# A change to a kernel

A Trainium2 kernel in raw Bass. Each change is traced through the code before it is run; then its result is given, and at the end why.

## The inputs

From the reference program:

~~~python
D_MODEL = 1024
BATCH = 1
SEQ = 256
DEPTH = 1
DEC_BATCH = 1
DEC_SEQ = 512
PAST_LEN = 128
POOL_WINDOWS = (2, 4, 8, 16)
N_POOL_GROUPS = 4
POOL_GROUP_DIM = D_MODEL // 8
POOL_DIM = N_POOL_GROUPS * POOL_GROUP_DIM
N_ATT_HEADS = 8
ATT_HEAD_DIM = D_MODEL // (2 * N_ATT_HEADS)
ATT_V_DIM = 2 * ATT_HEAD_DIM
ATT_DIM = N_ATT_HEADS * ATT_V_DIM
QKV_DIM = 3 * ATT_DIM
IN_DIM = POOL_DIM + QKV_DIM
ROPE_THETA = 10000.0
Q_BLOCK = 128
N_BRANCHES = 2
PEER_HEADS = 8
PEER_KEYS = 128
PEER_EXPERTS = PEER_KEYS * PEER_KEYS
PEER_TOPK = 16
PEER_KEY_DIM = 128
PEER_HALF = PEER_KEY_DIM // 2
TOKEN_CHUNK = 128
NORM_EPS = 1e-6
kernel_name = "hybrid_pool_diffattn_peer_encoder"
_drawn_inputs = setup_inputs
def setup_inputs(seed: int = 0) -> dict:
    key = jax.random.key(seed)
    ks = jax.random.split(key, 32)
    f32 = jnp.float32
    nrm = lambda k, shape, s: jax.random.normal(k, shape, dtype=f32) * s
    L, D = DEPTH, D_MODEL
    return {
        "x_prompt": nrm(ks[0], (BATCH, SEQ, D), 1.0),
        "x_sample": nrm(ks[1], (DEC_BATCH, DEC_SEQ, D), 1.0),
        "c_prompt": nrm(ks[2], (BATCH, D), 1.0),
        "c_sample": nrm(ks[3], (DEC_BATCH, D), 1.0),
        "w_ada": nrm(ks[4], (L, D, 6 * D), D ** -0.5),
        "b_ada": nrm(ks[5], (L, 6 * D), 0.02),
        "g_norm1": 1.0 + nrm(ks[6], (L, D), 0.02),
        "w_in": nrm(ks[7], (L, D, IN_DIM), D ** -0.5),
        "pool_w": nrm(ks[8], (L, N_POOL_GROUPS, POOL_GROUP_DIM, POOL_GROUP_DIM), POOL_GROUP_DIM ** -0.5),
        "pool_scale": 1.0 + nrm(ks[9], (L, POOL_DIM), 0.1),
        "w_pool_out": nrm(ks[10], (L, POOL_DIM, D), POOL_DIM ** -0.5),
        "lam_q1": nrm(ks[11], (L, ATT_HEAD_DIM), 0.1),
        "lam_k1": nrm(ks[12], (L, ATT_HEAD_DIM), 0.1),
        "lam_q2": nrm(ks[13], (L, ATT_HEAD_DIM), 0.1),
        "lam_k2": nrm(ks[14], (L, ATT_HEAD_DIM), 0.1),
        "g_sub": 1.0 + nrm(ks[15], (L, ATT_V_DIM), 0.02),
        "w_att_out": nrm(ks[16], (L, ATT_DIM, D), ATT_DIM ** -0.5),
        "w_gate": nrm(ks[17], (L, D, N_BRANCHES * D), D ** -0.5),
        "b_gate": nrm(ks[18], (L, N_BRANCHES * D), 0.02),
        "w_out": nrm(ks[19], (L, D, D), D ** -0.5),
        "g_norm2": 1.0 + nrm(ks[20], (L, D), 0.02),
        "w_peer_q": nrm(ks[21], (L, D, PEER_HEADS * PEER_KEY_DIM), D ** -0.5),
        "peer_keys": nrm(ks[22], (L, PEER_HEADS, 2, PEER_KEYS, PEER_HALF), PEER_HALF ** -0.5),
        "peer_u": nrm(ks[23], (L, PEER_EXPERTS, D), D ** -0.5),
        "peer_v": nrm(ks[24], (L, PEER_EXPERTS, D), PEER_HEADS ** -0.5),
        "g_final": 1.0 + nrm(ks[25], (D,), 0.02),
    }
def setup_inputs(seed=0):
    import zlib
    import numpy as np
    out = dict(_drawn_inputs(seed))
    spreads = {}
    factors = {'g_norm1': 3.728,
     'lam_k1': 3.525,
     'lam_q2': 3.7,
     'lam_k2': 4.762,
     'g_sub': 15.879,
     'b_gate': 7.79,
     'g_norm2': 9.541,
     'g_final': 7.405}
    for name, (base, spread) in spreads.items():
        noise = np.random.default_rng([zlib.crc32(name.encode()), seed]).standard_normal(out[name].shape)
        drawn = base * np.exp(spread * noise) if base else spread * noise
        out[name] = __import__('jax').numpy.asarray(drawn.astype(out[name].dtype))
    for name, factor in factors.items():
        out[name] = (out[name] * factor).astype(out[name].dtype)
    return out
~~~

## The kernel

This version passes the check below. Parts that the changes do not touch are left out, as marked.

~~~python
from contextlib import ExitStack
import numpy as np
import concourse.bass as bass
from concourse import mybir
F32 = mybir.dt.float32
F32R = mybir.dt.float32r
U32 = mybir.dt.uint32
ALU = mybir.AluOpType
ACT = mybir.ActivationFunctionType
AX = mybir.AxisListType
P = 128
D = 1024
KC = D // P
HEADS = 8
HALF = 64
TOPK = 16
SEQS = (256, 512)
# ... lines 18 to 27 left out
SEARCH_BODIES = 5
CROWDED = 29
# ... lines 30 to 46 left out
C_ID, C_ONE, C_ROT, C_IOTA, C_EDGE, C_N = 0, 128, 256, 384, 512, 512 + 4 * 16
V_G1, V_G2, V_BADA, V_BGATE, V_PSC, V_GSUB, V_LAM, V_N = 0, 8, 16, 64, 80, 84, 85, 85 + 4 * 64
def after(eng, sem, n):
    if isinstance(n, int) and n <= 0:
        return
    eng.wait_ge(sem, n)
def build(nc, consts, params, rope, keys, pool_w, g_final, x_t, weights, c_rows, table, rows_in, outs):
    with ExitStack() as ctx:
        def sb(name, shape, dt=F32):
            return ctx.enter_context(nc.sbuf_tensor(name, shape, dt))
        def sem(name):
            return ctx.enter_context(nc.semaphore(name))
# ... lines 59 to 61 left out
        x1_dram = scratch("x1_scratch", blocks, P, D)
        xg_dram = scratch("xg_scratch", 2, P, D)
        score_dram = scratch("score_scratch", blocks * HEADS, P, 2 * P)
        gt2_dram = scratch("gt2_scratch", 2, P, D)
# ... lines 66 to 69 left out
        iota = cst[:, C_IOTA:C_IOTA + P]
# ... lines 71 to 83 left out
        gsum = sb("gsum", [P, 16])
        pick_e, pick_g = sb("pick_e", [P, SLOTS], U32), sb("pick_g", [P, SLOTS])
        fin = sb("fin", [P, 16])
# ... lines 87 to 89 left out
        f_x1b, f_yb = sb("f_x1b", [P, 4, D]), sb("f_yb", [P, 4, D])
        trunk_memory = ExitStack()
        def trunk_sb(name, shape, dt=F32):
            return trunk_memory.enter_context(nc.sbuf_tensor(name, shape, dt))
# ... lines 94 to 139 left out
        place[0] = base_topk + KC * SMAX
        sc = lay(2, 4 * 2 * P)
        x1tok = lay(2, D)
        gt2row = lay(D)
# ... lines 144 to 155 stand in the diff
        hot1, hot2, hot2g = (hot_memory.enter_context(nc.sbuf_tensor(n, [P, 2, 4, P], F32))
                             for n in ("hot1", "hot2", "hot2g"))
        hot_memory.close()
        c_hi, c_lo = sb("c_hi", [P, 2, SMAX], F32R), sb("c_lo", [P, 2, SMAX], F32R)
# ... lines 160 to 162 left out
        late = whole(staged[:])[:, 0:5 * D].rearrange("p (x n) -> p x n", x=5)
        f_gf, f_gt2, f_x1a = late[:, 0, :], (late[:, 1, :], late[:, 2, :]), late[:, 3:5, :]
        dot, cf = small[:, 8:12], small[:, 12:16]
        sums, var = fin[:, 0:6], fin[:, 8:14]
        ps = ctx.enter_context(nc.psum_tensor("ps", [P, 8, 512], F32))
# ... lines 168 to 176 left out
        scaled, n_rounded, n_split = sem("scaled"), sem("n_rounded"), sem("n_split")
# ... lines 178 to 193 left out
        x1_turned, x1_copied, x1_stored = sem("x1_turned"), sem("x1_copied"), [sem("x1_stored0"), sem("x1_stored1")]
# ... lines 195 to 202 left out
        shifted, exped, sel_ready, sel_turned, sel_copied, expert_ready = (
            sem("shifted"), sem("exped"), sem("sel_ready"), sem("sel_turned"), sem("sel_copied"), sem("expert_ready"))
        hot1_ready, hot2_ready, hot2g_ready = sem("hot1_ready"), sem("hot2_ready"), sem("hot2g_ready")
        g_done, g_copied = sem("g_done"), sem("g_copied")
        picked = sem("picked")
        gates_stored = [sem("gates_stored0"), sem("gates_stored1")]
        raw_in = [sem("raw_in%d" % i) for i in range(4)]
        hi_ready, lo_ready, tile_done = sem("hi_ready"), sem("lo_ready"), sem("tile_done")
# ... lines 211 to 218 left out
        fin_in, x1b_in, y_ready, y_squared, y_var, y_rstd, y_final, y_stored = (
            sem("fin_in"), sem("x1b_in"), sem("y_ready"), sem("y_squared"), sem("y_var"),
# ... lines 221 to 223 left out
        def all_done(eng):
            n = phases[id(eng)] = phases.get(id(eng), 0) + 1
            eng.drain()
            eng.sem_inc(phase, 1)
# ... lines 228 to 233 left out
        def load_scores(eng, early, s):
            after(eng, score_free, s if early else s + 15)
            u, slot = (s, 0) if early else (s + 16, s % 2)
            eng.dma_start(score_in[:, slot].rearrange("p a n -> p (a n)"),
# ... lines 238 to 249 stand in the diff
            if k < 4 * CROWDED:
                return (k - 4 * SEARCH_BODIES,)
            return tuple(range(96 + 4 * (k - 4 * CROWDED), 100 + 4 * (k - 4 * CROWDED)))
        def search_of(k):
            if k < 4 * SEARCH_BODIES - 2:
                return k // 2, (0, 1) if k % 2 == 0 else (2, 3)
            if k < 4 * SEARCH_BODIES or k // 4 + 4 > 31:
# ... lines 257 to 262 left out
        qbase = [0, HEADS * SEQS[0] // P]
        tbase = [0, SEQS[0] // P]
        @block.sync
        def _(sp):
# ... lines 267 to 272 stand in the diff
                return weights[bass.ds(u, 1)].rearrange("a p n -> (a p) n")
            for u in range(ADA_RING):
                load_unit(weights[u], u)
            for g, S in enumerate(SEQS):
# ... lines 277 to 312 left out
                for tb in range(S // P):
                    sp.wait_ge(x1_copied, tbase[g] + tb + 1)
                    sp.dma_start(x1_dram[tbase[g] + tb], x1tok[:, tb % 2, :]).then_inc(x1_stored[tb % 2], 16)
                if g + 1 < len(SEQS):
                    sp.wait_ge(x1_copied, tbase[g] + S // P)
                    sp.wait_ge(scaled, 2 * KC)
# ... lines 319 to 321 left out
                sp.dma_start(gt2_dram[g], gt2row).then_inc(gt2_stored, 16)
                for h in range(HEADS):
                    sp.wait_ge(keyed_copied, 8 * g + h + 1)
                    dst = score_dram.rearrange("(t h) p n -> h p t n", h=HEADS)[h, :, tbase[g]:tbase[g] + S // P, :]
# ... lines 326 to 333 left out
                        sp.dma_start(xg_dram[x], xg_row[:, x, :]).then_inc(xg_stored, 16)
                for j in range(2):
                    sp.wait_ge(x1_stored[j], 16 * (tbase[g] + S // P) // 2)
                    sp.wait_ge(scores_stored[j], 64 * (g + 1))
# ... lines 338 to 348 stand in the diff
            def load_gates(i, half):
                after(sp, coef_ready, 4 * i - 4)
                src = gate_dram[:, :, bass.ds(4 * i, 4), :]
                sp.dma_start(gate_in[:, half].rearrange("p q j s -> p q (j s)"),
                             src.rearrange("q p j s -> p q (j s)")).then_inc(gate_loaded[half], 16)
            def load_act(i, t):
                after(sp, c_lo_ready, 4 * i + (t - 3))
# ... lines 356 to 363 stand in the diff
                sp.dma_start(x_tok[:, x, :], xg_dram[x]).then_inc(x_in, 16)
            for k in range(P):
                i, t = k // 4, k % 4
                load_tile(k + 4)
                if t == 0 and 0 < i < SEARCH_BODIES:
                    load_scores(sp, False, 2 * i + 1)
                if t == 2 and i < SEARCH_BODIES - 1:
                    load_scores(sp, False, 2 * i + 2)
                if t == 0 and SEARCH_BODIES <= i < 27:
                    load_scores(sp, False, i + 5)
                if k == P - 1:
# ... lines 375 to 391 stand in the diff
                    sp.wait_ge(lo_ready, K - 3)
                    sp.dma_start(raw[:, t, :], table[bass.ds(4 * i + (t + 4), 1), :, D:2 * D].rearrange("a p n -> (a p) n")
                                 ).then_inc(raw_in[t], 16)
                    load_act(i + 1, t)
# ... lines 396 to 406 stand in the diff
                for half in range(2):
                    i = 2 * ii + half
                    for t in range(4):
                        step(i, t, half)
# ... lines 411 to 416 stand in the diff
                sp.wait_ge(y_final, 3 + j)
                sp.dma_start(outs[1][0, j * P:(j + 1) * P, :], f_yb[:, j, :]).then_inc(y_stored, 16)
            sp.wait_ge(y_stored, 96)
        @block.tensor
        def _(pe):
            mm = nc.tensor.matmul
            pe.wait_ge(consts_in, 32)
            for g, S in enumerate(SEQS):
# ... lines 425 to 463 left out
                after(pe, keyed_copied, 8 * g)
# ... lines 465 to 494 left out
                def head(h, par_, do_proj, do_att):
# ... lines 496 to 522 left out
                    def project(x, i, bank, free_sem=None, free_n=0, part=(0, 1)):
                        after(pe, free_sem, free_n)
# ... lines 525 to 676 left out
                pe.wait_ge(x1_copied, tbase[g] + B)
# ... lines 678 to 719 left out
            def score(k, t):
                pe.wait_ge(lo_ready, k + 1)
# ... lines 722 to 727 left out
            def combine(k, t, start=False, stop=False):
                pe.wait_ge(lo_ready, k + (P + 1))
# ... lines 730 to 743 left out
            def gate_step(s, parity, taken):
                pe.wait_ge(sel_copied, taken)
                pe.wait_ge(hot1_ready, s + 1)
                pe.wait_ge(hot2g_ready, s + 1)
# ... lines 748 to 751 left out
                last.then_inc(g_done, 1)
# ... lines 753 to 792 left out
        def _(act):
            A = nc.scalar.activation
            act.wait_ge(consts_in, 32)
            act.wait_ge(c_in, 16)
            for x in range(2):
                A(sigm[:, 4 * x:4 * x + 4], c_row[:, 4 * x:4 * x + 4], ACT.Sigmoid).then_inc(c_sigmoid, 1)
            act.wait_ge(lam_dot, 1)
            A(small[:, 2:4], small[:, 0:2], ACT.Exp).then_inc(lam_exp, 1)
            for g, S in enumerate(SEQS):
                B = S // P
                nsq = 2 * KC * g
                def squares(n0):
                    for c in range(KC):
                        if c >= 2:
                            act.wait_ge(sq_summed, n0 + c - 1)
                        A(sq[:, c % 2, 0:S], hbuf[:, c, 0:S], ACT.Square).then_inc(sq_ready, 1)
# ... lines 809 to 811 left out
                if g == 0:
                    act.wait_ge(var_ready, 1)
                    A(rstd[:, 0:S], rstd[:, 0:S], ACT.Sqrt).then_inc(rstd_ready, 1)
# ... lines 815 to 818 left out
                if g:
                    act.wait_ge(var_ready, 2 * g + 1)
                    A(rstd[:, 0:S], rstd[:, 0:S], ACT.Sqrt).then_inc(rstd_ready, 1)
                def shift(n, dst, c):
                    act.wait_ge(scaled, KC * (2 * g + n) + c + 1)
# ... lines 824 to 826 left out
                def split_weights(j, u, i, later=0):
                    act.wait_ge(unit_in[u % 2], 16 * later + 16 * (u // 2 + 1))
                    o = (u % 2) * UNIT + i * TILE
                    nc.scalar.copy(w_hi[:, j, :], ring[:, o:o + TILE]).then_inc(w_hi_ready, 1)
                if g == 0:
                    for c in range(KC):
                        act.wait_ge(scaled, c + 1)
                        A(n_plain[c], hbuf[:, c, 0:S], ACT.Identity, bias=mod[:, c, 0:1]).then_inc(n_shifted, 1)
# ... lines 835 to 838 left out
                for c in range(4):
                    act.wait_ge(p_done, 4 * g + c + 1)
                    nc.scalar.copy(pbuf[:, c, PAD:PAD + S], ps[:, c % 2, 0:S]).then_inc(p_copied, 1)
# ... lines 842 to 845 left out
                def root_variance(x):
                    half = ovar[:, x * HEADS // 2:(x + 1) * HEADS // 2, 0:S]
                    act.wait_ge(o_var, 8 * g + (x + 1) * HEADS // 2)
                    A(half, half, ACT.Sqrt).then_inc(o_rstd, 1)
# ... lines 850 to 856 left out
                def head(h, par_, do_proj, do_att):
# ... lines 858 to 862 left out
                    def expo(j):
# ... lines 864 to 866 left out
                        for m in range(2):
                            last = A(expd[:, pe_, m, 0:S], score_bank(j, m), ACT.Exp,
                                     bias=small[:, 4 + 2 * pe_ + m:5 + 2 * pe_ + m], scale=HALF ** -0.5,
# ... lines 870 to 877 left out
                    def raw_out(x, i, bank):
                        act.wait_ge(proj[x], hg + 1)
                        if x == "v":
                            after(act, v_turned, hg)
                            nc.scalar.copy(vh[:, 0, 0:S], ps[:, bank, 0:S]).then_inc(vt_copied, 1)
                        else:
                            after(act, roped[x], hg)
                            nc.scalar.copy(qkraw[:, i, 0:S], ps[:, bank, 0:S]).then_inc(copied[x], 1)
                    def mix_out(c):
                        act.wait_ge(mix_done, 4 * g + c + 1)
                        A(pdif[:, c, 0:S], ps[:, 7, 0:S], ACT.Copy,
                          scale=par[:, V_PSC + c:V_PSC + c + 1]).then_inc(mix_copied, 1)
# ... lines 890 to 902 left out
                    if do_att:
# ... lines 904 to 910 left out
                        nc.scalar.copy(vh[:, 1, 0:S], ps[:, 7 - 2 * two, 0:S]).then_inc(copied["v"], 1)
# ... lines 912 to 950 left out
                    if do_att:
                        act.wait_ge(pv_done, hg)
                        after(act, o_summed, hg - 1)
                        A(sq[:, 0, 0:S], ps[:, 1, 0:S], ACT.Square).then_inc(o_squared, 1)
# ... lines 955 to 957 left out
                        nc.scalar.copy(dst, ps[:, 1, 0:S]).then_inc(o_copied, 1)
# ... lines 959 to 975 left out
                def round_z(c):
                    act.wait_ge(z_ready, 8 * g + c + 1)
                    nc.scalar.copy(n_hi[:, c, 0:S], zbuf[:, c, 0:S]).then_inc(z_rounded, 1)
                for c in range(KC):
# ... lines 980 to 988 left out
                    for m in range(2):
                        last = A(expd[:, c % 2, m, 0:S], ps[:, zbanks[c % 2][m], 0:S], ACT.Sigmoid,
                                 bias=par[:, V_BGATE + 8 * m + c:V_BGATE + 8 * m + c + 1])
# ... lines 992 to 1005 left out
                def x1_out(t):
                    act.wait_ge(x1_turned, tbase[g] + t + 1)
                    if t >= 2:
                        act.wait_ge(x1_stored[t % 2], 16 * ((tbase[g] + t) // 2))
                    nc.scalar.copy(x1tok[:, t % 2, :].rearrange("p (a n) -> p a n", a=2),
                                   ps[:, 6:8, :]).then_inc(x1_copied, 1)
                act.wait_ge(var_ready, 2 * g + 2)
                A(rstd[:, 0:S], rstd[:, 0:S], ACT.Sqrt).then_inc(rstd_ready, 1)
                for c in range(KC + g):
# ... lines 1015 to 1018 left out
                    if g and c:
                        act.wait_ge(norm_done, KC * g + c)
                        nc.scalar.copy(n_hi[:, c - 1, 0:S], obuf[:, c - 1, 0:S]).then_inc(h2_rounded, 1)
                act.wait_ge(gt2_done, g + 1)
                nc.scalar.copy(gt2row.rearrange("p (a n) -> p a n", a=2), ps[:, 6:8, :]).then_inc(gt2_copied, 1)
                for h in range(HEADS + 1):
                    if h < HEADS:
# ... lines 1026 to 1028 left out
                        nc.scalar.copy(qh[:, h % 2, 0:S], ps[:, h % 2, 0:S]).then_inc(pq_copied, 1)
                        if g and h < HEADS - 3:
                            late_weights(KC + 3 + h)
                    if g == 0 and h in (4, 6):
                        x = h // 2 - 2
                        act.wait_ge(xg_turned, x + 1)
                        nc.scalar.copy(xg_row[:, x, :].rearrange("p (a n) -> p a n", a=2), ps[:, 6:8, :]
                                       ).then_inc(xg_copied, 1)
                    if h:
# ... lines 1038 to 1042 left out
                        nc.scalar.copy(sc[:, m % 2, 0:2 * S].rearrange("p (a n) -> p a n", n=512),
                                       ps[:, bank:bank + S // 256, :]).then_inc(keyed_copied, 1)
            copy = nc.scalar.copy
            def split_tile(i, t):
                after(act, raw_in[t % 4], 16 * i + 16 * (t // 4 + 1))
                after(act, tile_done, 4 * i + (t - 1))
                copy(t_hi[:, t % 2, :], raw[:, t % 4, :]).then_inc(hi_ready, 1)
            def gelu(k):
                act.wait_ge(tile_done, k + 1)
                after(act, act_stored[k % 4], 16 * (k // 4))
                A(act_out[:, k % 4, :], ps[:, k % 2, :], ACT.Gelu).then_inc(gelu_done, 1)
            def split_coef(k, t):
                act.wait_ge(coef_ready, k + 1)
# ... lines 1056 to 1066 stand in the diff
                if s % 8 == 0 and Q >= 2:
                    act.wait_ge(gates_stored[Q % 2], 16 * (Q // 2))
                act.wait_ge(g_done, s + 1)
                copy(staged[:, Q % 2, :, col:col + 4],
# ... lines 1071 to 1074 left out
            def exp_block(b0, nb, n):
                act.wait_ge(shifted, n)
                v = sel[:, 2, b0 * P:(b0 + nb) * P]
                A(v, v, ACT.Exp).then_inc(exped, 1)
# ... lines 1079 to 1086 stand in the diff
                A(dot[:, t:t + 1], dot[:, t:t + 1], ACT.Gelu)
                act.drain()
                A(cf[:, t:t + 1], dot[:, t:t + 1], ACT.Copy, scale=pick_g[:, bass.ds(j, 1)]).then_inc(cf_ready, 1)
            exp_block(0, 2, 1)
            all_done(act)
            split_tile(0, 0)
            for k in range(P):
                stage, t = (k // 4 - SEARCH_BODIES) // 8 + 1, k % 4
# ... lines 1095 to 1100 stand in the diff
                    scale_hot(s)
                    if s:
# ... lines 1103 to 1111 stand in the diff
            gelu(P - 1)
            split_coef(0, 0)
            def square(x, src):
                act.wait_ge(y_ready, x + 1)
                A(f_x1a[:, x, :] if x < 2 else f_x1b[:, x - 2, :], src, ACT.Square, accum_out=sums[:, x:x + 1]).then_inc(y_squared, 1)
            def root(x):
                act.wait_ge(y_var, x + 1)
                A(var[:, x:x + 1], var[:, x:x + 1], ACT.Sqrt).then_inc(y_rstd, 1)
            def turn(i, t, static=None, last=False):
                if not (last and t == 3):
                    split_tile(32 + i, t + 1)
                    split_coef(4 * i + (t + 1), t + 1)
                for j in (slots_of(static) if static is not None else (4 * i + (P + t),)):
                    gathered(j - 1, (j - 1) % 4 if static is not None else (t + 3) % 4)
# ... lines 1126 to 1134 stand in the diff
                    turn(i, t)
            for t in range(4):
                turn(31, t, last=True)
            gathered(SLOTS - 1, 3)
# ... lines 1139 to 1149 left out
        def _(dve):
            V = nc.vector
            tt, ts, stt = V.tensor_tensor, V.tensor_scalar, V.scalar_tensor_tensor
            iota16 = iota[:, 0:TOPK]
# ... lines 1154 to 1166 left out
            def search(early, s, col, part):
# ... lines 1168 to 1178 left out
                elif part == 2:
                    tt(cand[:, 0], best[:, 0, :].unsqueeze(2).broadcast_to(square),
                       best[:, 1, :].unsqueeze(1).broadcast_to(square), ALU.add)
# ... lines 1182 to 1189 left out
                else:
                    V.tensor_copy(sel[:, 2, bass.ds(col, TOPK)], pair[:])
                    tt(cand[:].rearrange("p x a b -> p (x a) b"),
                       jf[:].rearrange("p x a -> p (x a)").unsqueeze(2).broadcast_to((P, 2 * TOPK, TOPK)),
# ... lines 1194 to 1250 left out
            for u in range(ADA_RING):
# ... lines 1252 to 1254 left out
                dve.sem_inc(ada_done, 1)
            for x, home in enumerate((ovar, obuf)):
# ... lines 1257 to 1264 left out
                dve.sem_inc(ada_done, 1)
# ... lines 1266 to 1268 left out
            for g, S in enumerate(SEQS):
# ... lines 1270 to 1275 left out
                def norm(n, dst):
                    if g or n:
                        dve.wait_ge(sq_summed, nsq + KC * (n + 1))
                        inverse(rstd[:, 0:S], ps[:, 2, 0:S], D).then_inc(var_ready, 1)
                    dve.wait_ge(rstd_ready, 2 * g + n + 1)
                    for d in range(KC + 2 * max(1 - n, g)):
                        if d < KC:
                            stt(out=dst[:, d, 0:S], in0=hbuf[:, d, 0:S], scalar=scl[:, g, n, d:d + 1],
                                in1=rstd[:, 0:S], op0=ALU.mult, op1=ALU.mult).then_inc(scaled, 1)
                        if n == 0 and g and d >= 2:
                            c = d - 2
                            dve.wait_ge(n_rounded, KC * g + c + 1)
                            stt(out=n_lo[:, c, 0:S], in0=hbuf[:, c, 0:S], scalar=mod[:, c, g:g + 1],
                                in1=n_hi[:, c, 0:S].bitcast(F32), op0=ALU.add, op1=ALU.subtract).then_inc(n_split, 1)
# ... lines 1290 to 1297 left out
                if g == 0:
                    silu(1)
                    for c in range(KC):
                        dve.wait_ge(n_rounded, c + 1)
                        stt(out=n_lo[:, c, 0:S], in0=hbuf[:, c, 0:S], scalar=mod[:, c, 0:1],
                            in1=n_hi[:, c, 0:S].bitcast(F32), op0=ALU.add, op1=ALU.subtract).then_inc(n_split, 1)
# ... lines 1304 to 1308 left out
                def head(h, par_, do_proj, do_att):
# ... lines 1310 to 1332 left out
                    def rope_(x, i):
# ... lines 1334 to 1340 left out
                        tt(dst, dst, rtmp[:, 0:S], ALU.add).then_inc(roped[x], 1)
# ... lines 1342 to 1383 left out
                def branches(c, j):
# ... lines 1385 to 1390 left out
                    tt(z, z, att, ALU.add).then_inc(z_ready, 1)
# ... lines 1392 to 1408 left out
                def split_z(c):
                    dve.wait_ge(z_rounded, c + 1)
                    tt(n_lo[:, c, 0:S], zbuf[:, c, 0:S], n_hi[:, c, 0:S].bitcast(F32), ALU.subtract
# ... lines 1412 to 1445 left out
            four = (P, 4, P)
            def hot_keys(s):
                j = s % 2
# ... lines 1449 to 1457 stand in the diff
            def coefficient(i, t, half):
                dve.wait_ge(act_loaded[t % 4], 16 * i + 16)
                dve.wait_ge(gate_loaded[half], 16 * (i // 2) + 16)
                c = act_in[:, t % 4, :].rearrange("p (q s) -> p q s", q=QUARTERS)
                tt(c, c, gate_in[:, half, :, t % 4, :], ALU.mult).then_inc(coef_ready, 1)
            def split_coef(k, t):
                dve.wait_ge(c_hi_ready, k + 1)
                tt(c_lo[:, t % 2, :], act_in[:, t % 4, :], c_hi[:, t % 2, :].bitcast(F32),
                   ALU.subtract).then_inc(c_lo_ready, 1)
            def shift_block(b0, nb):
# ... lines 1468 to 1471 left out
                tt(v, v, gsum[:, 0:h].unsqueeze(2).broadcast_to((P, h, TOPK)), ALU.subtract).then_inc(shifted, 1)
            def norm_block(b0, nb, n, out, done):
# ... lines 1474 to 1480 left out
                tt(out.rearrange("p (h k) -> p h k", k=TOPK), v, gsum[:, 0:h].unsqueeze(2).broadcast_to((P, h, TOPK)),
                   ALU.mult).then_inc(done, 1)
            def row_dot(j, t, x):
                dve.wait_ge(row_in[t], 16 * (j // 4) + 16 if isinstance(j, int) else j)
                V.tensor_tensor_reduce(out=rows[:, t, 0:D], in0=rows[:, t, 0:D], in1=x_tok[:, x, :], scale=1.0, scalar=0.0,
                                       op0=ALU.mult, op1=ALU.add, accum_out=dot[:, t:t + 1]).then_inc(dotted, 1)
            def row_add(j, t, x, opens=False):
                dve.wait_ge(cf_ready, j + 1)
                if opens:
                    ts(g_acc[:, x, :], rows[:, t, D:2 * D], cf[:, t:t + 1], None, ALU.mult).then_inc(row_used, 1)
                else:
                    stt(out=g_acc[:, x, :], in0=rows[:, t, D:2 * D], scalar=cf[:, t:t + 1], in1=g_acc[:, x, :],
# ... lines 1493 to 1497 left out
            all_done(dve)
            def use_slot(j):
                row_dot(j, j % 4, j // P)
# ... lines 1501 to 1506 stand in the diff
                if block is not None and t == 0:
# ... lines 1508 to 1513 stand in the diff
                    use_slot(j)
                m, parts = search_of(k)
                for part in parts:
                    search(False, m, P * (m // 8 % 2) + 16 * (m % 8), part)
                if block is not None and t == 2:
                    half = block % 2
                    norm_block(half, 1, block, sel[:, 2, half * P:(half + 1) * P], sel_ready)
            coefficient(0, 0, 0)
# ... lines 1522 to 1528 stand in the diff
            def scale(x, y):
                dve.wait_ge(y_rstd, x + 1)
                stt(out=y, in0=y, scalar=var[:, x:x + 1], in1=f_gf, op0=ALU.mult, op1=ALU.mult).then_inc(y_final, 1)
            def finish_gathered(x):
                y = g_acc[:, x, :]
                dve.wait_ge(fin_in, 80)
                dve.drain()
                tt(y, y, f_gt2[0], ALU.mult)
                dve.drain()
                tt(y, y, f_x1a[:, x, :], ALU.add).then_inc(y_ready, 1)
            def turn(i, t, half, static=None, last=False):
                if static is not None:
                    slots = slots_of(static)
                    use_slot(slots[0])
                else:
                    dve.wait_ge(row_in[t], 16 * i + 16 * (P // 4 + 1))
                    V.tensor_tensor_reduce(out=rows[:, t, 0:D], in0=rows[:, t, 0:D], in1=x_tok[:, 1, :], scale=1.0,
                                           scalar=0.0, op0=ALU.mult, op1=ALU.add, accum_out=dot[:, t:t + 1]
                                           ).then_inc(dotted, 1)
                if not (last and t == 3):
                    split_coef(4 * i + (t + 1), t + 1)
                    dve.wait_ge(hi_ready, 4 * i + (P + t + 2))
                    tt(t_lo[:, (t + 1) % 2, :], raw[:, (t + 1) % 4, :], t_hi[:, (t + 1) % 2, :].bitcast(F32),
                       ALU.subtract).then_inc(lo_ready, 1)
# ... lines 1553 to 1555 left out
                if not (last and t >= 2):
                    over = t >= 2
                    if over:
                        dve.wait_ge(act_loaded[t - 2], 16 * i + 32)
                        dve.wait_ge(gate_loaded[1 - half], (8 * (i - half) + 16) if half == 0 else 8 * (i - 1) + 32)
                    else:
                        dve.wait_ge(act_loaded[t + 2], 16 * i + 16)
                        dve.wait_ge(gate_loaded[half], 8 * (i - half) + 16)
                    c = act_in[:, (t + 2) % 4, :].rearrange("p (q s) -> p q s", q=QUARTERS)
                    tt(c, c, gate_in[:, 1 - half if over else half, :, (t + 2) % 4, :], ALU.mult).then_inc(coef_ready, 1)
                if static is None:
                    dve.drain()
                    row_add(4 * i + (P + t - 1), (t + 3) % 4, 1)
# ... lines 1569 to 1579 stand in the diff
                    for t in range(4):
                        turn(2 * ii + half, t, half)
            for i in (30, 31):
                for t in range(4):
# ... lines 1584 to 1587 left out
            dve.wait_ge(x1b_in, 64)
            def merge(j):
                dve.wait_ge(last_done, j + 1)
                y = f_yb[:, j, :]
                tt(y.rearrange("p (a n) -> p a n", a=2), ps[:, bank_of(j):bank_of(j) + 2, :],
                   f_gt2[1].rearrange("p (a n) -> p a n", a=2), ALU.mult)
                dve.drain()
                tt(y, y, f_x1b[:, j, :], ALU.add).then_inc(y_ready, 1)
            invert(1)
            scale(1, g_acc[:, 1, :])
# ... lines 1598 to 1601 left out
            scale(2, f_yb[:, 0, :])
            invert(3)
            merge(3)
            scale(3, f_yb[:, 1, :])
            invert(4)
            scale(4, f_yb[:, 2, :])
            invert(5)
            scale(5, f_yb[:, 3, :])
        @block.gpsimd
        def _(pool):
            G = nc.gpsimd
            for g, S in enumerate(SEQS):
                L = S + 2 * PAD
                def lower(n, j, u, i):
                    pool.wait_ge(w_hi_ready, n + (SPLIT_TILES * g + 1))
                    o = (u % 2) * UNIT + i * TILE
                    G.tensor_tensor(w_lo[:, j, :], ring[:, o:o + TILE], w_hi[:, j, :].bitcast(F32), ALU.subtract
                                    ).then_inc(w_lo_ready, 1)
                def window(c, w):
                    pool.wait_ge(p_copied, 4 * g + c + 1)
                    src, lo = pbuf[:, c, :], 0
                    for n in range(c + 1):
# ... lines 1624 to 1627 left out
                        G.tensor_tensor(dst[:, lo:L - lo], src[:, lo - back:L - lo - back],
# ... lines 1629 to 1632 left out
                    G.tensor_scalar(mean, mean, 1.0 / w, None, ALU.mult)
                    pool.drain()
                    G.tensor_tensor(mean[:, 0:PAD], mean[:, 0:PAD], edge[:, c, 0:PAD], ALU.mult)
                    G.tensor_tensor(mean[:, S - PAD:S], mean[:, S - PAD:S], edge[:, c, PAD:2 * PAD], ALU.mult)
                    pool.drain()
                    G.tensor_tensor(pdif[:, c, 0:S], mean, pbuf[:, c, PAD:PAD + S], ALU.subtract).then_inc(pool_diff, 1)
# ... lines 1639 to 1642 left out
                for c in range(4):
                    if g:
                        lower(c, 1 + c % 2, b, c)
                    if c == 1:
                        if g:
                            all_done(pool)
                        G.memset(pbuf[:, :, 0:PAD], 0.0)
                        G.memset(pbuf[:, :, PAD + S:L], 0.0)
# ... lines 1651 to 1664 left out
                        for x in range(1 + c % 2):
                            load_scores(pool, True, 3 * (c // 2 - 1) + 1 + c % 2 + x)
            for t in range(2 * KC):
                lower(LATE + t, t % 3, ubase[1] + 17 + t // 4, t % 4)
# ... lines 1669 to 1690 stand in the diff
def shape_constants():
    c = np.zeros((P, C_N), np.float32)
    c[:, C_ID:C_ID + P] = np.eye(P)
    c[:, C_ONE:C_ONE + P] = 1
# ... lines 1695 to 1709 left out
def kernel(**inputs):
# ... lines 1711 to 1733 left out
    def cols(v):
        return v.reshape(-1, P).T
    params = np.zeros((P, V_N), f)
    for at, v in ((V_G1, a["g_norm1"]), (V_G2, a["g_norm2"]), (V_BADA, a["b_ada"]), (V_BGATE, a["b_gate"]),
                  (V_PSC, a["pool_scale"]), (V_GSUB, a["g_sub"])):
        c = cols(v[0])
# ... lines 1740 to 1747 left out
    eu = a["peer_u"][0].reshape(P, P, KC, P).transpose(1, 3, 2, 0).reshape(P, P, D)
    ev = a["peer_v"][0].reshape(P, P, D).transpose(1, 0, 2)
# ... lines 1750 to 1765 left out
~~~

## The check

Each version is built for the chip and then run in the instruction-level simulator with its race detector on. The run must end, and the outputs must be finite and agree with the reference within bounds. A version can fail by a data race, a semaphore race, a deadlock, NaN or inf, wrong values, a read of memory that it has not written, or a refusal by the build. The simulator fills memory that was never written with NaN and refuses most reads of bytes that still belong to an earlier tile.

## Change 1, to the kernel above

~~~diff
--- before.py
+++ after.py
@@ -144,12 +144,12 @@
         diag = lay(KC, P)
         xg_row = lay(2, D)
         trunk_memory.close()
-        raw = sb("raw", [P, 4, D])
         t_hi, t_lo = sb("t_hi", [P, 2, D], F32R), sb("t_lo", [P, 2, D], F32R)
         act_out, act_in = sb("act_out", [P, 4, SMAX]), sb("act_in", [P, 4, SMAX])
+        raw = sb("raw", [P, 4, D])
         gate_in = sb("gate_in", [P, 2, QUARTERS, 4, STAGE])
         staged = sb("staged", [P, 2, P, STAGE])
-        sel_t = sb("sel_t", [P, 3, 2 * P])
+        sel_t, sel_n = sb("sel_t", [P, 3, 2 * P]), sb("sel_n", [P, 2, 2 * P])
         rows = sb("rows", [P, 4, 2 * D])
         x_tok, g_acc = sb("x_tok", [P, 2, D]), sb("g_acc", [P, 2, D])
         hot_memory = ExitStack()
@@ -238,12 +238,17 @@
                           score_dram[bass.ds(u, 1)].rearrange("a p n -> (a p) n")
                           ).then_inc(score_loaded[0 if early else 1 + slot], 16)
         def slots_of(k):
-            if k < 4 * SEARCH_BODIES:
+            if k < 16 or P - 4 <= k < P:
                 return ()
             if k < 4 * CROWDED:
-                return (k - 4 * SEARCH_BODIES,)
-            j = 96 + 2 * (k - 4 * CROWDED)
-            return (j, j + 1) if k < P + 8 else (k,)
+                return (k - 16,)
+            if k < P - 4:
+                j = 100 + 2 * (k - 4 * CROWDED)
+                return (j, j + 1)
+            if k < P + 4:
+                return (k - 12,)
+            j = 120 + 2 * (k - P - 4)
+            return (j, j + 1) if k < P + 16 else (k,)
         def steps_of(k):
             if k < 4 * SEARCH_BODIES or k >= P - 4:
                 return ()
@@ -267,6 +272,10 @@
             sp.dma_start(par[:], params).then_inc(consts_in, 16)
             sp.dma_start(cst[:], consts).then_inc(consts_in, 16)
             sp.dma_start(c_row, c_rows).then_inc(c_in, 16)
+            def load_tile(K):
+                after(sp, lo_ready, K - 3)
+                n = K // P
+                sp.dma_start(raw[:, K % 4, :], table[K % P, :, n * D:(n + 1) * D]).then_inc(raw_in[K % 4], 16)
             def load_unit(u, half):
                 sp.dma_start(ring[:, half * UNIT:(half + 1) * UNIT], u).then_inc(unit_in[half], 16)
             def weight_unit(u):
@@ -338,11 +347,12 @@
                 sp.wait_ge(gt2_stored, 16 * (g + 1))
                 if g == 0:
                     sp.wait_ge(xg_stored, 32)
+                else:
+                    sp.wait_ge(scaled, 4 * KC)
+                    sp.wait_ge(x1_copied, tbase[g] + S // P)
+                    for k in range(4):
+                        load_tile(k)
             all_done(sp)
-            def load_tile(K):
-                after(sp, lo_ready, K - 3)
-                n = K // P
-                sp.dma_start(raw[:, K % 4, :], table[K % P, :, n * D:(n + 1) * D]).then_inc(raw_in[K % 4], 16)
             def store_act(k):
                 sp.wait_ge(gelu_done, k + 1)
                 sp.dma_start(act_dram[k], act_out[:, k % 4, :]).then_inc(act_stored[k % 4], 16)
@@ -356,8 +366,6 @@
                 after(sp, act_stored[t], 16 * i + 16)
                 sp.dma_start(act_in[:, t, :], act_dram[bass.ds(4 * i + t, 1)].rearrange("a p n -> (a p) n")
                              ).then_inc(act_loaded[t], 16)
-            for k in range(4):
-                load_tile(k)
             for x in range(2):
                 load_scores(sp, False, x)
             for x in range(2):
@@ -375,17 +383,12 @@
                     for half in range(2):
                         sp.wait_ge(gates_stored[half], 16 * QUARTERS // 2)
                     load_gates(0, 0)
-                    load_act(0, 0)
+                if k == P // 2:
+                    for t in range(4):
+                        load_act(0, t)
                 if k:
                     store_act(k - 1)
             store_act(P - 1)
-            load_gates(1, 1)
-            for t in range(1, 4):
-                load_act(0, t)
-            sp.dma_start(f_gf, g_final).then_inc(fin_in, 16)
-            for x in range(2):
-                sp.dma_start(f_gt2[x], gt2_dram[x]).then_inc(fin_in, 16)
-                sp.dma_start(f_x1a[:, x, :], x1_dram[x]).then_inc(fin_in, 16)
             def step(i, t, half, last=False):
                 if not last:
                     K = 4 * i + (P + 4 + t)
@@ -396,11 +399,15 @@
             for i in range(4):
                 for t in range(4):
                     step(i, t, i % 2)
+                    if i == 0 and t == 0:
+                        load_gates(1, 1)
                 load_gates(i + 2, i % 2)
                 if i == 0:
-                    for j in range(4):
-                        sp.dma_start(f_x1b[:, j, :], x1_dram[2 + j]).then_inc(x1b_in, 16)
-                if i == 2:
+                    sp.dma_start(f_gf, g_final).then_inc(fin_in, 16)
+                    for x in range(2):
+                        sp.dma_start(f_gt2[x], gt2_dram[x]).then_inc(fin_in, 16)
+                        sp.dma_start(f_x1a[:, x, :], x1_dram[x]).then_inc(fin_in, 16)
+                if i == 3:
                     sp.wait_ge(y_final, 1)
                     sp.dma_start(outs[0][0, 0:P, :], g_acc[:, 0, :]).then_inc(y_stored, 16)
             with sp.Fori(2, 15) as ii:
@@ -411,6 +418,8 @@
                     load_gates(i + 2, half)
             for t in range(4):
                 step(30, t, 0)
+            for j in range(4):
+                sp.dma_start(f_x1b[:, j, :], x1_dram[2 + j]).then_inc(x1b_in, 16)
             sp.wait_ge(y_final, 2)
             sp.dma_start(outs[0][0, P:2 * P, :], g_acc[:, 1, :]).then_inc(y_stored, 16)
             for j in range(4):
@@ -1056,11 +1065,22 @@
                 act.wait_ge(tile_done, k + (P - 1))
                 copy(c_hi[:, t % 2, :], act_in[:, t % 4, :]).then_inc(c_hi_ready, 1)
             def scale_hot(s):
-                act.wait_ge(hot2_ready, s + 1)
+                col = P * ((s // 32) % 2) + 4 * (s % 32)
+                if s >= 96:
+                    act.wait_ge(hot2_ready, s - 95)
+                    act.wait_ge(g_done, s - 1)
+                    for x in range(4):
+                        last = A(hot2g[:, s % 2, x, :], hot2[:, s % 2, x, :], ACT.Copy,
+                                 scale=sel_t[:, 2, col + x:col + x + 1])
+                    last.then_inc(hot2g_ready, 1)
+                    return
+                for x in range(4):
+                    A(hot2[:, s % 2, x, :], iota, ACT.Abs, bias=sel_n[:, 0, col + x:col + x + 1])
+                act.drain()
                 after(act, g_done, s - 1)
-                col = P * ((s // 32) % 2) + 4 * (s % 32)
                 for x in range(4):
-                    last = A(hot2g[:, s % 2, x, :], hot2[:, s % 2, x, :], ACT.Copy, scale=sel_t[:, 2, col + x:col + x + 1])
+                    last = A(hot2g[:, s % 2, x, :], hot2[:, s % 2, x, :], ACT.Relu,
+                             bias=sel_t[:, 2, col + x:col + x + 1], scale=sel_n[:, 1, col + x:col + x + 1])
                 last.then_inc(hot2g_ready, 1)
             def copy_gates(s):
                 Q, col = s // 8, 4 * (s % 8)
@@ -1079,8 +1099,11 @@
             def take_block(stage):
                 act.wait_ge(sel_turned, stage)
                 half = (stage + 1) % 2
-                copy(sel_t[:, :, half * P:(half + 1) * P], ps[:, 2, 0:3 * P].rearrange("p (x n) -> p x n", x=3)
-                     ).then_inc(sel_copied, 1)
+                copy(sel_t[:, :, half * P:(half + 1) * P], ps[:, 2, 0:3 * P].rearrange("p (x n) -> p x n", x=3))
+                A(sel_n[:, :, half * P:(half + 1) * P], ps[:, 2, P:3 * P].rearrange("p (x n) -> p x n", x=2), ACT.Copy,
+                  scale=-1.0)
+                act.drain()
+                act.sem_inc(sel_copied, 1)
             def gathered(j, t):
                 act.wait_ge(dotted, j + 1)
                 after(act, row_used, j - 3)
@@ -1095,6 +1118,9 @@
                 if t == 0 and (k // 4 - SEARCH_BODIES) % 8 == 0 and stage:
                     take_block(stage)
                 split_tile(k // 4, t + 1)
+                for j in slots_of(k):
+                    if j:
+                        gathered(j - 1, (j - 1) % 4)
                 if k:
                     gelu(k - 1)
                 for s in steps_of(k):
@@ -1103,9 +1129,6 @@
                         copy_gates(s - 1)
                 if k == P - 4:
                     copy_gates(STEPS - 1)
-                for j in slots_of(k):
-                    if j:
-                        gathered(j - 1, (j - 1) % 4)
                 if t == 1 and (k // 4 + 1 - SEARCH_BODIES) % 8 == 0:
                     b = (k // 4 + 1 - SEARCH_BODIES) // 8 + 2
                     exp_block(b % 2, 1, b)
@@ -1126,9 +1149,9 @@
             for i in range(4):
                 for t in range(4):
                     turn(i, t, static=P + 4 * i + t)
-                    if (i, t) == (1, 2):
+                    if (i, t) == (2, 2):
                         square(0, g_acc[:, 0, :])
-                    if (i, t) == (2, 0):
+                    if (i, t) == (3, 0):
                         root(0)
             with act.Fori(4, 31) as i:
                 for t in range(4):
@@ -1449,9 +1472,10 @@
                 half = (s // 32) % 2
                 cols = slice(P * half + 4 * (s % 32), P * half + 4 * (s % 32) + 4)
                 dve.wait_ge(sel_copied, s // 32 + 1)
-                after(dve, hot2g_ready, s - 1)
-                tt(hot2[:, j], sel_t[:, 1, cols].unsqueeze(2).broadcast_to(four), iota.unsqueeze(1).broadcast_to(four),
-                   ALU.is_equal).then_inc(hot2_ready, 1)
+                if s >= 96:
+                    dve.wait_ge(hot2g_ready, s - 1)
+                    tt(hot2[:, j], sel_t[:, 1, cols].unsqueeze(2).broadcast_to(four),
+                       iota.unsqueeze(1).broadcast_to(four), ALU.is_equal).then_inc(hot2_ready, 1)
                 after(dve, g_done, s - 1)
                 tt(hot1[:, j], sel_t[:, 0, cols].unsqueeze(2).broadcast_to(four), iota.unsqueeze(1).broadcast_to(four),
                    ALU.is_equal).then_inc(hot1_ready, 1)
@@ -1501,6 +1525,10 @@
                 if j:
                     dve.drain()
                     row_add(j - 1, (j - 1) % 4, (j - 1) // P, opens=(j - 1) % P == 0)
+            def lower_tile(K):
+                dve.wait_ge(hi_ready, K + 1)
+                tt(t_lo[:, K % 2, :], raw[:, K % 4, :], t_hi[:, K % 2, :].bitcast(F32), ALU.subtract).then_inc(lo_ready, 1)
+            lower_tile(0)
             for k in range(P):
                 i, t = k // 4, k % 4
                 block = (i + 1 - SEARCH_BODIES) // 8 + 2 if (i + 1 - SEARCH_BODIES) % 8 == 0 else None
@@ -1508,6 +1536,7 @@
                     shift_block(block % 2, 1)
                 for s in steps_of(k):
                     hot_keys(s)
+                lower_tile(k + 1)
                 for j in slots_of(k):
                     if j == 0:
                         dve.wait_ge(x_in, 32)
@@ -1522,7 +1551,6 @@
             coefficient(0, 1, 0)
             dve.wait_ge(g_done, STEPS)
             split_coef(0, 0)
-            dve.wait_ge(lo_ready, P + 1)
             def invert(x):
                 dve.wait_ge(y_squared, x + 1)
                 inverse(var[:, x:x + 1], sums[:, x:x + 1], D).then_inc(y_var, 1)
@@ -1569,11 +1597,11 @@
             for i in range(4):
                 for t in range(4):
                     turn(i, t, i % 2, static=P + 4 * i + t)
-                    if (i, t) == (1, 1):
+                    if (i, t) == (2, 1):
                         finish_gathered(0)
-                    if (i, t) == (1, 3):
+                    if (i, t) == (2, 3):
                         invert(0)
-                    if (i, t) == (2, 1):
+                    if (i, t) == (3, 1):
                         scale(0, g_acc[:, 0, :])
             with dve.Fori(2, 15) as ii:
                 for half in range(2):
@@ -1669,22 +1697,15 @@
                 if t in SCORES_AT:
                     load_scores(pool, True, Z_SEARCHES + SCORES_AT.index(t))
             all_done(pool)
-            def lower_tile(K, t):
-                pool.wait_ge(hi_ready, K + 1)
-                G.tensor_tensor(t_lo[:, t % 2, :], raw[:, t % 4, :], t_hi[:, t % 2, :].bitcast(F32), ALU.subtract
-                                ).then_inc(lo_ready, 1)
             def gather(j):
                 after(pool, row_used, j - 3)
                 G.indirect_dma_start(rows[:, j % 4, :], None, rows_in,
                                      bass.IndirectOffsetOnAxis(ap=pick_e[:, j:j + 1], axis=0)
                                      ).then_inc(row_in[j % 4], 16)
-            lower_tile(0, 0)
             pool.wait_ge(expert_ready, 1)
             for j in range(AHEAD):
                 gather(j)
             for k in range(2 * P):
-                if k < P:
-                    lower_tile(k + 1, k + 1)
                 for j in slots_of(k):
                     if j + AHEAD < SLOTS:
                         gather(j + AHEAD)
~~~

### Trace

1. The hunks in order.
 - Layout: `raw` moves behind `t_hi, t_lo, act_out, act_in`; new `sel_n` [P, 2, 2 * P], 2 KiB per partition.
 - `slots_of`: new mapping of trips to gathered slots.
 - SP: `load_tile` defined earlier, four tile loads moved before `all_done(sp)`; `load_act(0, t)` moved to k = 64; `load_gates(1, 1)`, the `fin_in` loads, the first output store and the `f_x1b` loads moved.
 - ACT: `scale_hot` builds `hot2` itself for s < 96; `take_block` also writes `sel_n` from PSUM bank 2; `gathered` moves ahead of `gelu` and `scale_hot`; `square(0)` and `root(0)` move.
 - DVE: `hot_keys` writes `hot2` only for s >= 96; `lower_tile` comes from Pool; a `lo_ready` wait goes; the finish for block 0 moves.
 - Pool: `lower_tile` goes.

2. The layout. `t_hi`, `t_lo` take 16 KiB per partition and `act_out`, `act_in` 16 KiB with SMAX at 512, so `raw` starts 32 KiB into the late area rather than at its front. The early loads write there after `sp.wait_ge(scaled, 4 * KC)`, which is 32 and covers both norms of both sequences, and after x1_copied 6. Which trunk buffers lie under that range is set in lines 94 to 139, left out, so no finding is taken from it. The SBUF total cannot be formed either; growth is 2 KiB.

3. `slots_of` by hand with P = 128, CROWDED = 29. k = 16 gives 0, k = 115 gives 99. k = 116 gives (100, 101), k = 123 gives (114, 115). k = 124 to 127 give none. k = 128 gives 116, k = 131 gives 119, k = 132 gives (120, 121), k = 143 gives (142, 143), k = 144 gives 144. Every slot appears once and in order, so the mapping itself closes.

4. SP moves. `load_act(0, t)` at k = 64 waits `act_stored[t]` for 16. `gelu(4 + t)` waits the same 16 before a second store of that slot can follow, so only the first store meets it. `load_gates(1, 1)` has an `after` of 0 and sits behind `step(0, 0)`, which waits lo_ready 129, that is tile 128; DVE makes that at k = 127. DVE first needs gate_loaded[1] in turn (0, 2), so this closes. The `fin_in` loads give 5 * 16 = 80, matching `dve.wait_ge(fin_in, 80)`. `x1b_in` gives 64, waited only after turns 30 and 31.

5. The finish of block 0. Slot 127 is used at k = 135, which is (1, 3); its `row_add` runs in `use_slot(128)` at k = 136, which is (2, 0). `finish_gathered(0)` at (2, 1) follows, `square(0)` at (2, 2), `invert(0)` at (2, 3), `root(0)` at (3, 0), `scale(0, ...)` at (3, 1), and SP waits y_final 1 after step (3, 3). These chain without a loop.

6. `lower_tile` on DVE. It waits `hi_ready` K + 1; ACT's `split_tile` for tile K waited tile_done K - 1, so the matmuls of tile K - 2 are past before `t_lo[:, K % 2, :]` is overwritten. The last call, K = 128, gives lo_ready 129, so the removed wait of P + 1 is supplied by DVE's own work, and turn (0, 0) next waits hi_ready 130 for tile 129. PE's `score` still waits lo_ready k + 1. Closed.

7. The new ACT arithmetic. `take_block` writes the negatives of rows 1 and 2 into `sel_n`, drains, then increments `sel_copied`, so `sel_n` has a writer before `scale_hot` reads it. Abs gives |iota - key|; Relu with bias gate and scale -gate gives gate at distance 0 and gate * (1 - d), not above 0, for whole d >= 1, given a positive softmax gate. `act.drain()` separates the Abs writes of `hot2` from the Relu reads; ScalarE and VectorE may read PSUM, as the Trainium skill's PSUM page has it. At s = 96 DVE writes `hot2[:, 0]` after hot2g_ready 95, so `scale_hot(94)` has finished with that slot. Closed.

8. The moved `gathered`. The ACT order at trip k is now `split_tile(k // 4, t + 1)`, then `gathered(j - 1, ...)` for each slot, `gelu(k - 1)`, then `scale_hot(s)`. DVE's order is `hot_keys(s)` for all steps, `lower_tile(k + 1)`, then `use_slot(j)`. Can ACT's wait for `dotted` meet DVE's wait for `hot2g_ready`? First trips: at k = 20 steps are (0,) and the slot is 4. ACT waits `dotted` for j - 1 = 3, so 4, produced by DVE at k = 19. No loop.

9. Middle trip, k = 115: step 95, slot 99. ACT waits dotted 99, from slot 98 at k = 114. DVE's `hot_keys(95)` has no `hot2` work and waits g_done 94, that is gate step 93. DVE and ACT issued its operands by k = 113. Still no loop, because with one slot per trip `gathered` only asks for the previous trip's dot.

10. First crowded trip, k = 116: `steps_of(116)` is range(96, 100), `slots_of(116)` is (100, 101). ACT runs `gathered(99, 3)`, then `gathered(100, 0)`. The latter begins with `act.wait_ge(dotted, j + 1)`, so dotted >= 101. The 101st increment is `row_dot(100, ...)`, issued by `use_slot(100)` on DVE in this same trip.

11. DVE before that, at k = 116: `hot_keys(96)` waits hot2g_ready 95 and g_done 95; `hot_keys(97)` waits 96 and 96. Those can be met by steps up to 95, whose `scale_hot` ran at k = 115 or earlier. `hot_keys(98)` executes `dve.wait_ge(hot2g_ready, s - 1)`, so 97. The 97th increment is `last.then_inc(hot2g_ready, 1)` in `scale_hot(96)`.

12. Could `scale_hot(96)` already have been issued? It stands in `for s in steps_of(k)` at k = 116, below `gathered(100, 0)`. Step 96 appears in no other trip. Could `dotted` reach 101 otherwise? The other increment, in the dynamic branch of DVE's `turn`, comes much later. So ACT stands at dotted 101 and DVE stands at hot2g_ready 97; each holds what the other needs behind it in its own instruction stream. The skill's PSUM page gives ScalarE and VectorE queues as strict FIFO, so neither passes its wait. The second wait in `hot_keys(98)`, g_done 97, would need PE's `gate_step(96)`, which itself waits hot2g_ready 97: the same loop again.

13. Does the old order explain why this was harmless? The removed `for j in slots_of(k)` lines stood after `scale_hot`, so ACT finished steps 96 to 99 before asking for slot 100's dot, and DVE could pass `hot_keys(98)`. Moving the block above is what closes the cycle.

14. Weighing. Nothing printed before k = 116 fails; the early loads into `raw` rest on left-out layout, and remain a lesser possibility of a data race. The wait cycle between ACT's `gathered(100, 0)` and DVE's `hot_keys(98)` holds on every schedule, since it depends only on program order and semaphore counts. The forecast is a deadlock in the first crowded trip.

Verdict before the run: it deadlocks (chance of passing: 3 in 100).

### Result

The version deadlocked.

~~~text
DeadlockException: Deadlock detected!
simulate(): machine quiescent with 7 timeline(s) still parked — deadlock:
  Core 0: ACT waits for DVE, DVE waits for ACT.
  The program has branches, so an instruction said to be still to come may never run.
  Core 0: ACT is stuck at I-9046 (EventSemaphore, just before kernel.py:1110): dotted (Sem227) is 100 and must be >= 101. DVE I-16471 (ISA, kernel.py:1509) would add 1, but comes 7 instructions after I-13977, where DVE is stuck; 59 more instructions would add to it.
  Core 0: DVE is stuck at I-13977 (TensorTensor, kernel.py:1477): hot2g_ready (Sem194) is 96 and must be >= 97. ACT I-9058 (Activation, kernel.py:1073) would add 1, but comes 10 instructions after I-9046, where ACT is stuck; 31 more instructions would add to it.
  Core 0: SP is stuck at I-835 (DMACopy, kernel.py:358): gelu_done (Sem207) is 115 and must be >= 116. ACT I-9052 (Activation, kernel.py:1062) would add 1, but comes 5 instructions after I-9046, where ACT is stuck; 12 more instructions would add to it.
  Core 0: PL is stuck at I-15540 (RegisterMove, just before kernel.py:1702): row_used (Sem229) is 99 and must be >= 100. DVE I-13991 (TensorScalarPtr, kernel.py:1516) would add 1, but comes 9 instructions after I-13977, where DVE is stuck; 60 more instructions would add to it.
  Core 0: PE is stuck at I-4939 (RegisterAlu, just before kernel.py:759): hot2g_ready (Sem194) is 96 and must be >= 97. ACT I-9058 (Activation, kernel.py:1073) would add 1, but comes 10 instructions after I-9046, where ACT is stuck; 31 more instructions would add to it.
~~~

## Trying a fix

Steps 10 to 12 found this fault: ACT's `dotted` 100 of 101 is `gathered(100, 0)`, DVE's `hot2g_ready` 96 of 97 is `hot_keys(98)`. Only a crowded trip's second slot needs its own trip's dot, so that call alone must follow `scale_hot`; trips 117 to 123 share the slip.

~~~diff
--- before.py
+++ after.py
@@ -1119,5 +1119,5 @@
                     take_block(stage)
                 split_tile(k // 4, t + 1)
-                for j in slots_of(k):
+                for j in slots_of(k)[:1]:
                     if j:
                         gathered(j - 1, (j - 1) % 4)
@@ -1130,4 +1130,6 @@
                 if k == P - 4:
                     copy_gates(STEPS - 1)
+                for j in slots_of(k)[1:]:
+                    gathered(j - 1, (j - 1) % 4)
                 if t == 1 and (k // 4 + 1 - SEARCH_BODIES) % 8 == 0:
                     b = (k // 4 + 1 - SEARCH_BODIES) // 8 + 2
~~~

At k = 116 the early call is `gathered(99, 3)`, whose dot belongs to k = 115. `scale_hot(96)` to `scale_hot(99)` then release DVE, which reaches `use_slot(100)` and feeds the late `gathered(100, 0)`. At k = 117 the early `gathered(101, 1)` uses a dot from k = 116. No count or space changes. The remaining risk is a fault in the moved loads or the later finish of block 0, which the deadlock kept from running. Chance of passing: 80 in 100.

The patched version passed the check.

The run confirms that no trip locks any more and that the outputs agree; the patched version was not run on a chip. The deadlock had not kept all the moved loads from running: SP stood at `store_act(115)` in trip 116, past the early tile loads and `load_act(0, t)`, and only `load_gates(1, 1)`, the `fin_in` loads and the `f_x1b` loads were still to come. The patch cures the fault and adds no wait. It gives up the early place of `gathered` for the second slot in the eight trips 116 to 123, where that place cannot hold. The single-slot trips and the first slots keep it.

## Why change 1 failed

A wait can be met only if the increment that it needs does not depend, directly or through other engines, on work that stands later in the waiting engine's own queue. The rule has force here because neither engine passes its wait (step 12). Before the change, the slot loop stood below `scale_hot`, which protected these waits. A chip would hang too (not run): the skill's debugging page names unsatisfiable semaphore waits as a cause.

The trace in hindsight. The forecast was right. Steps 10 to 12 decided it and hold.

Step 2 left open what lies under `raw`, since that rests on left-out lines, and step 14 kept it as a possible race. The patched version retains the new layout and the early tile loads and passed, so the check finds no race there; it was not run on a chip. The arithmetic of `scale_hot`, the later finish of block 0 and the `load_act` move also stand unchanged in the patched version.

To carry over. When a wait is moved ahead of other work on one engine, check every trip, above all those with several items: a wait, such as the second item's here, may need an increment made in that same trip, behind a peer engine's wait on the work just postponed.
